# A change to a kernel

A Trainium2 kernel in raw Bass. Each change is traced through the code before it is run; then its result is given, and at the end why.

## The inputs

From the reference program:

~~~python
D_MODEL = 1024
BATCH = 1
SEQ = 2048
DEPTH = 1
DEC_BATCH = 8
DEC_SEQ = 8
PAST_LEN = 16384
PAGE_SIZE = 128
N_MIXERS = 2
SSM_WIDTH = D_MODEL // 2
SSM_GROUP = 16
SSM_GROUPS = SSM_WIDTH // SSM_GROUP
SSM_STATE = 64
SGU_WIDTH = D_MODEL
SGU_HEADS = 8
SGU_HEAD_DIM = SGU_WIDTH // SGU_HEADS
CHUNK = 128
N_EXPERT_GROUPS = 4
EXPERTS_PER_GROUP = 4
N_EXPERTS = N_EXPERT_GROUPS * EXPERTS_PER_GROUP
TOP_K = 2
D_EXPERT = D_MODEL // 4
EPS = 1e-6
kernel_name = "hybrid_s5_sgu_hmoe_step"
_drawn_inputs = setup_inputs
def setup_inputs(seed: int = 0) -> dict:
    key = jax.random.key(seed)
    ks = jax.random.split(key, 32)
    f32 = jnp.float32
    n = jnp.arange(SSM_STATE, dtype=f32)
    return {
        "x_prompt": _normal(ks[0], (BATCH, SEQ, D_MODEL), 1.0),
        "x_sample": _normal(ks[1], (DEC_BATCH, DEC_SEQ, D_MODEL), 1.0),
        "state_ssm_re": _normal(ks[2], (DEC_BATCH, SSM_GROUPS, SSM_STATE), 0.1),
        "state_ssm_im": _normal(ks[3], (DEC_BATCH, SSM_GROUPS, SSM_STATE), 0.1),
        "norm_mix": 1.0 + _normal(ks[4], (DEPTH, D_MODEL), 0.05),
        "norm_ffn": 1.0 + _normal(ks[5], (DEPTH, D_MODEL), 0.05),
        "norm_final": 1.0 + _normal(ks[6], (D_MODEL,), 0.05),
        "ssm_w_in": _normal(ks[7], (D_MODEL, SSM_WIDTH), D_MODEL ** -0.5),
        "ssm_lambda_re": -0.5 + _normal(ks[8], (SSM_GROUPS, SSM_STATE), 0.01),
        "ssm_lambda_im": math.pi * n[None, :] + _normal(ks[9], (SSM_GROUPS, SSM_STATE), 0.01),
        "ssm_log_step": jax.random.uniform(ks[10], (SSM_GROUPS,), f32, math.log(1e-3), math.log(1e-1)),
        "ssm_b_re": _normal(ks[11], (SSM_GROUPS, SSM_STATE, SSM_GROUP), (2 * SSM_GROUP) ** -0.5),
        "ssm_b_im": _normal(ks[12], (SSM_GROUPS, SSM_STATE, SSM_GROUP), (2 * SSM_GROUP) ** -0.5),
        "ssm_c_re": _normal(ks[13], (SSM_GROUPS, SSM_GROUP, SSM_STATE), (2 * SSM_STATE) ** -0.5),
        "ssm_c_im": _normal(ks[14], (SSM_GROUPS, SSM_GROUP, SSM_STATE), (2 * SSM_STATE) ** -0.5),
        "ssm_d": 1.0 + _normal(ks[15], (SSM_GROUPS, SSM_GROUP), 0.1),
        "ssm_w_out": _normal(ks[16], (SSM_WIDTH, 2 * D_MODEL), SSM_WIDTH ** -0.5),
        "sgu_w_in": _normal(ks[17], (D_MODEL, 2 * SGU_WIDTH), D_MODEL ** -0.5),
        "sgu_norm_g": 1.0 + _normal(ks[18], (SGU_WIDTH,), 0.05),
        "sgu_norm_b": _normal(ks[19], (SGU_WIDTH,), 0.02),
        "sgu_w_s": _normal(ks[20], (SGU_HEADS, CHUNK, CHUNK), CHUNK ** -0.5),
        "sgu_b_s": 1.0 + _normal(ks[21], (SGU_HEADS, CHUNK), 0.1),
        "sgu_w_out": _normal(ks[22], (SGU_WIDTH, D_MODEL), SGU_WIDTH ** -0.5),
        "moe_router_group": _normal(ks[23], (DEPTH, D_MODEL, N_EXPERT_GROUPS), D_MODEL ** -0.5),
        "moe_router_expert": _normal(ks[24], (DEPTH, D_MODEL, N_EXPERTS), D_MODEL ** -0.5),
        "moe_w_gate": _normal(ks[25], (DEPTH, N_EXPERTS, D_MODEL, D_EXPERT), D_MODEL ** -0.5),
        "moe_w_up": _normal(ks[26], (DEPTH, N_EXPERTS, D_MODEL, D_EXPERT), D_MODEL ** -0.5),
        "moe_w_down": _normal(ks[27], (DEPTH, N_EXPERTS, D_EXPERT, D_MODEL), D_EXPERT ** -0.5),
    }
def setup_inputs(seed=0):
    import zlib
    import numpy as np
    out = dict(_drawn_inputs(seed))
    spreads = {}
    factors = {}
    for name, (base, spread) in spreads.items():
        noise = np.random.default_rng([zlib.crc32(name.encode()), seed]).standard_normal(out[name].shape)
        drawn = base * np.exp(spread * noise) if base else spread * noise
        out[name] = jnp.asarray(drawn.astype(out[name].dtype))
    for name, factor in factors.items():
        out[name] = (out[name] * factor).astype(out[name].dtype)
    return out
~~~

## The kernel

This version passes the check below. Parts that the changes do not touch are left out, as marked.

~~~python
from contextlib import ExitStack
import concourse.bass as bass
from concourse import mybir
F32 = mybir.dt.float32
I32 = mybir.dt.int32
U32 = mybir.dt.uint32
F32R = mybir.dt.float32r
ALU = mybir.AluOpType
ACT = mybir.ActivationFunctionType
AX = mybir.AxisListType.X
ds = bass.ds
P = 128
D = 1024
SEQ, DECB, DECS = 2048, 8, 8
L = 8
NCH = DECB + SEQ // L
NP_CH = SEQ // L
NT = NCH * L
KD = D // P
W = 512
G, GC, ST = 32, 16, 64
PR = G // 2
CB = W // P
TT = -(-NT // P)
TF = NT // P
LAST = NT - TF * P
NG, NEG, NE = 4, 4, 16
DE = 256
SLOTS = (2 * NT + NE * (P - 1)) // P
EPS = 1e-6
INV_2PI = 0.15915494309189535
ROUND = 12582912.0
PI_HI, PI_MID, PI_LO = 6.28125, 0.0019350051879882812, 3.0199159819e-07
PI_IN = 3.1415925
RSQRT_SEED = 1597463007.0
EW = KD * 2 * DE + (DE // P) * D
CUTS, UP_CUTS = 3, 2
CW = EW // CUTS
FULL = 2 * NT // P
C_EXP, C_AT, C_NEXT, C_USED = (i * SLOTS for i in range(4))
SKIP = 1
NF = 4
def hybrid_kernel(nc, x_rows, x_cols, s0, par, b_in, c_in, d_in, gmix, gffn, gfin, w_in, w_out, w_route,
                  w_gu, w_dn, y_out, st_out):
    uD = nc.dram_tensor("u_by_step", (L, P, CB, NCH), F32, kind="Internal").ap()
    yD = nc.dram_tensor("y_by_block", (CB, P, 8, NCH), F32, kind="Internal").ap()
    x2D = nc.dram_tensor("x_sums", (NT + P, D), F32, kind="Internal").ap()
    xnD = nc.dram_tensor("x_normed", (NT, D), F32, kind="Internal").ap()
    outer = ExitStack()
    with outer:
        scope = [outer]
        def sb(name, shape, dt=F32):
            return scope[0].enter_context(nc.sbuf_tensor(name, shape, dt))
        def sem(name):
            return outer.enter_context(nc.semaphore(name))
        def cut(ap, n):
            return ap[0:n]
        pbig = outer.enter_context(nc.psum_tensor("pbig", [P, 8, 512], F32))
        ident = sb("ident", [P, P])
        ones = sb("ones", [P, P])
        upper = sb("upper", [P, P])
# ... lines 62 to 72 left out
        U = sb("U", [P, G, NCH])
        FO = sb("FO", [P, 2, PR, DECB + 1])
        mix = ExitStack()
        scope[0] = mix
        PAR = sb("PAR", [P, 3, PR])
        s0_sb = sb("s0_sb", [P, 2, PR, DECB])
        BC = sb("BC", [P, 4, PR, GC])
        d_sb = sb("d_sb", [P, G])
        gm_sb = sb("gm_sb", [P, KD])
        sm = sb("sm", [P, 10, PR])
        PW = sb("PW", [P, 3, L + 1, PR])
        PH = sb("PH", [P, 2, 8, PR])
        tq = sb("tq", [P, 2, PR * 4])
        BB = sb("BB", [P, 2, PR, GC])
        WT = sb("WT", [P, 2, PR, NP_CH])
        E = sb("E", [P, 2, PR, L * GC])
        CL = sb("CL", [P, 2, PR, (L + 1) * GC])
        T = sb("T", [P, G, L * GC])
# ... lines 91 to 96 left out
        AN = uT[1][:, :, :].rearrange("p b k -> p (b k)")[:, 0:5 * 9 * PR].rearrange("p (f l r) -> p f l r", f=5, l=9)
# ... lines 98 to 101 left out
        Kp = [sb(f"Kp{b}", [GC, 8, L * GC]) for b in range(2)]
        kd = sb("kd", [GC, 8, GC])
# ... lines 104 to 106 left out
        ES = [sb(f"ES{b}", [P, 2, P]) for b in range(2)]
        MZ = [sb(f"MZ{b}", [P, 2, 2, P]) for b in range(2)]
        NS = [sb(f"NS{b}", [P, 2, P]) for b in range(2)]
# ... lines 110 to 112 left out
        TS = [sb(f"TS{b}", [P, 2, P]) for b in range(2)]
# ... lines 114 to 137 left out
        WR = sb("WR", [P, 2 * EW])
        WH = sb("WH", [P, 2 * EW], F32R)
        WL = sb("WL", [P, 2 * EW], F32R)
# ... lines 141 to 147 left out
        EE = sb("EE", [P, TT, NG, NEG])
# ... lines 149 to 182 left out
        scope[0] = est
        fx = [sb(f"fx{b}", [P, D]) for b in range(NF)]
        fo = [sb(f"fo{b}", [P, D]) for b in range(NF)]
        fss = sb("fss", [P, NF])
        fnv = sb("fnv", [P, 2, NF])
        fj = sb("fj", [P, D])
        est.close()
        names = """par_in win_in con_in c_g1 c_pool dch w_scaled act_small pws_ready pool_chain cl_ready tabs_ready
            x_in0 x_in1 sq_done red_done ss_done var_done std_done um_done u_evac u_stored u_in
            k_done k_evac t_in t_zero tr_done mz_done v_done v_used es_done cp_done z_done scan_done turned_on sp_done k_full y_done gelu_done fo_done
            y_stored y_in dchb mz_zero st_stored
            wout_in w2_hi w2_lo ys_done ys_hi ys_lo a_done sig_done x2_done xn_done xr_in0 xr_in1 x2_st0 x2_st1 xn_st0 xn_st1 xt_done xt_evac rl_done rl_evac ssq_done dchc
            dchd dche exp_d cnt_done one_hot_done tbl_done ctl_done d_iota d_ready exp_in
            gat0 gat1 xgt_done xgt_evac xgt_lo gu_done h_done sl_done ht_done ht_evac hi_split lo_split dn_done dn_evac wts
acc_done spare_set f_in0 f_in1 f_in2 f_in3 f_sq f_out f_st0 f_st1 f_st2 f_st3 dchf f_std""".split()
        S = {n: sem(n) for n in names}
        block = outer.enter_context(nc.Block())
        def steps(eng, n, step):
            step(0, 0)
            step(1, 1)
            with eng.Fori(1, n // 2) as i:
                step(2 * i, 0)
                step(2 * i + 1, 1)
        def early(t, n=2):
            return isinstance(t, int) and t < n
        def used(eng, t):
            return eng.value_load(ctrl[0:1, ds(C_AT + t, 1)], min_val=0, max_val=EW) != SKIP
        class Chain:
            def __init__(self, eng, s):
                self.eng, self.s, self.n = eng, s, 0
            def __call__(self, ins):
                self.n += 1
                ins.then_inc(self.s, 1)
                self.eng.wait_ge(self.s, self.n)
        @block.sync
        def _(sp):
            for dst_, src in ((PAR[:, :, :], par), (s0_sb[:, :, :, :], s0), (BC[:, :, :, :], b_in),
                              (d_sb[:, :], d_in), (gm_sb[:, :], gmix)):
                sp.dma_start(dst_, src).then_inc(S["par_in"], 16)
            sp.dma_start(w1[:, :, :], w_in).then_inc(S["win_in"], 16)
            for j in range(2):
                sp.dma_start(xT[j][:, :, :], x_cols[j]).then_inc(S[f"x_in{j}"], 16)
            sp.dma_start(gf_b[:, :], gffn.partition_broadcast(P)).then_inc(S["con_in"], 16)
            sp.dma_start(gl_b[:, :], gfin.partition_broadcast(P)).then_inc(S["con_in"], 16)
            sp.dma_start(wr_sb[:, :, :], w_route).then_inc(S["con_in"], 16)
            for j in range(L):
                sp.wait_ge(S["u_evac"], CB * (j + 1))
                if j + 2 < L:
                    sp.wait_ge(S["sq_done"], j + 1)
                    sp.dma_start(xT[j % 2][:, :, :], x_cols[j + 2]).then_inc(S[f"x_in{j % 2}"], 16)
                sp.dma_start(uD[j], uT[j % 2][:, :, :]).then_inc(S["u_stored"], 16)
                sp.wait_ge(S["u_stored"], 16 * (j + 1))
                for cb in range(CB):
                    sp.dma_start(U[j * GC:(j + 1) * GC, cb * 8:(cb + 1) * 8, :],
                                 uD[j].rearrange("(g c) b k -> b c g k", c=GC)[cb]).then_inc(S["u_in"], 16)
                if j >= L - 4:
                    n = j - (L - 4)
                    sp.wait_ge(S["k_full"], n + 1)
                    sp.wait_ge(S["t_zero"], 1)
                    for i in range(L):
                        sp.dma_start(T[i * GC:(i + 1) * GC, n * 8:(n + 1) * 8, i * GC:L * GC],
                                     Kp[n % 2][:, :, 0:(L - i) * GC]).then_inc(S["t_in"], 16)
            sp.wait_ge(S["um_done"], CB * L)
            sp.wait_ge(S["tabs_ready"], 1)
            sp.wait_ge(S["t_in"], 16 * L * 4)
            sp.dma_start(w2[:, :, :], w_out).then_inc(S["wout_in"], 16)
            for cb in range(CB):
                sp.wait_ge(S["gelu_done"], 8 * (cb + 1))
                sp.dma_start(yD[cb], U[:, cb * 8:(cb + 1) * 8, :]).then_inc(S["y_stored"], 16)
                if cb == CB - 1:
                    sp.wait_ge(S["fo_done"], 2 * PR)
                    sp.wait_ge(S["y_done"], G)
                sp.wait_ge(S["y_stored"], 16 * (cb + 1))
                for g in range(8):
# ... lines 257 to 259 left out
            def c_load(t, b, rows=P):
                if not early(t):
                    sp.wait_ge(S["x2_done"], t - 1)
                sp.dma_start(cut(xr[b], rows)[:, :], x_rows[ds(t * P, rows), :]).then_inc(S[f"xr_in{b}"], 16)
            def c_store(t, b, rows=P):
                sp.wait_ge(S["x2_done"], t + 1)
                sp.dma_start(x2D[ds(t * P, rows), :], cut(x2[b], rows)[:, :]).then_inc(S[f"x2_st{b}"], 16)
                sp.wait_ge(S["xn_done"], t + 1)
                sp.dma_start(xnD[ds(t * P, rows), :], cut(xn[b], rows)[:, :]).then_inc(S[f"xn_st{b}"], 16)
# ... lines 269 to 293 left out
            def f_load(t, b, rows=P):
                sp.dma_start(cut(fx[b], rows)[:, :], x2D[ds(t * P, rows), :]).then_inc(S[f"f_in{b}"], 16)
            def f_store(t, b, rows=P):
                sp.wait_ge(S["f_out"], t + 1)
                sp.dma_start(y_out[ds(t * P, rows), :], cut(fo[b], rows)[:, :]).then_inc(S[f"f_st{b}"], 16)
# ... lines 299 to 314 left out
        def _(pool):
# ... lines 316 to 322 left out
            ch(pool.affine_select(out=upper[:, :], in_=upper[:, :], compare_op=ALU.is_gt, fill=0.0, base=0,
                                  pattern=[[1, P]], channel_multiplier=-1))
            pool.memset(T[:, :, :], 0.0).then_inc(S["t_zero"], 1)
            pool.wait_ge(S["pws_ready"], 1)
            def cmul(ore, oim, are, aim, bre, bim, ta, tb):
                ch(pool.tensor_tensor(ta, are, bre, ALU.mult))
                ch(pool.tensor_tensor(ore, aim, bim, ALU.mult))
                ch(pool.tensor_tensor(ore, ta, ore, ALU.subtract))
                ch(pool.tensor_tensor(ta, are, bim, ALU.mult))
                ch(pool.tensor_tensor(oim, aim, bre, ALU.mult))
                ch(pool.tensor_tensor(oim, ta, oim, ALU.add))
            m, hp = L + 1, PR // 2
            def v4(ap):
                return ap.rearrange("p r (d c) -> p r d c", c=GC)
            def over_c(ap, h):
                return ap[:, :, h].rearrange("p d r -> p r d").unsqueeze(3).to_broadcast([P, hp, m, GC])
            def over_d(ap, h):
                return ap[:, h, :].unsqueeze(2).to_broadcast([P, hp, m, GC])
            for h in (slice(0, hp), slice(hp, PR)):
                cre, cim = over_d(BC[:, 2, :, :], h), over_d(BC[:, 3, :, :], h)
# ... lines 343 to 353 left out
            for j in range(L):
                bre, bim = BB[:, 0, :, :], BB[:, 1, :, :]
                pre = PW[:, 0, L - 1 - j, :].unsqueeze(2).to_broadcast([P, PR, GC])
                pim = PW[:, 1, L - 1 - j, :].unsqueeze(2).to_broadcast([P, PR, GC])
                tj = p1[:, 0:PR * GC].rearrange("p (r c) -> p r c", c=GC)
                cmul(E[:, 0, :, j * GC:(j + 1) * GC], E[:, 1, :, j * GC:(j + 1) * GC], bre, bim, pre, pim, tj, None)
            ch(pool.memset(WT[:, 0, :, 0:1], 1.0))
            ch(pool.memset(WT[:, 1, :, 0:1], 0.0))
            for l in range(8):
                n = 1 << l
                for h in ((slice(0, PR),) if n < NP_CH // 2 else (slice(0, hp), slice(hp, PR))):
                    m = h.stop - h.start
                    pre = PH[:, 0, l, h].unsqueeze(2).to_broadcast([P, m, n])
                    pim = PH[:, 1, l, h].unsqueeze(2).to_broadcast([P, m, n])
                    tl = p1[:, 0:m * n].rearrange("p (r k) -> p r k", k=n)
                    cmul(WT[:, 0, h, n:2 * n], WT[:, 1, h, n:2 * n], WT[:, 0, h, 0:n], WT[:, 1, h, 0:n], pre, pim, tl, None)
            pre = PW[:, 0, L, :].unsqueeze(2).to_broadcast([P, PR, DECB])
            pim = PW[:, 1, L, :].unsqueeze(2).to_broadcast([P, PR, DECB])
            cmul(F0[:, 0, :, :], F0[:, 1, :, :], s0_sb[:, 0, :, :], s0_sb[:, 1, :, :], pre, pim,
                 p1[:, 0:PR * DECB].rearrange("p (r k) -> p r k", k=DECB), None)
            pool.memset(p1[:, 0:1], 0.0).then_inc(S["tabs_ready"], 1)
            pool.wait_ge(S["um_done"], CB * (L - 1))
            pool.wait_ge(S["sq_done"], L - 1)
            for b in range(2):
                pool.memset(MZ[b][:, :, :, :], 0.0).then_inc(S["mz_zero"], 1)
            pool.wait_ge(S["um_done"], CB * L)
            pool.wait_ge(S["u_evac"], CB * L)
            pool.wait_ge(S["u_stored"], 16 * L)
            for b in range(2):
                pool.memset(Sp[b][:, :, DECB:DECB + 1], 0.0).then_inc(S["mz_zero"], 1)
            pool.wait_ge(S["t_in"], 16 * L * 4)
            def b_copy(r, b):
                if not early(r):
                    pool.wait_ge(S["y_done"], 2 * r - 2)
                pool.tensor_copy(NS[b][:, :, :], CL[:, :, ds(r, 1), GC:(L + 1) * GC].rearrange("p a o k -> p a (o k)")).then_inc(S["cp_done"], 1)
                pool.tensor_copy(TS[b][:, :, :], T[:, ds(2 * r, 2), :]).then_inc(S["cp_done"], 1)
                pool.tensor_copy(Sp[b][:, :, 0:DECB], s0_sb[:, :, ds(r, 1), :].rearrange("p a o k -> p a (o k)")).then_inc(S["cp_done"], 1)
            def b_states(r, b):
                pool.wait_ge(S["turned_on"], 2 * r + 2)
                pool.tensor_tensor(Sp[b][:, 0, DECB + 1:NCH + 1], z[b][:, 0, :], r2[b][:, 1, :], ALU.subtract).then_inc(S["sp_done"], 1)
                pool.tensor_tensor(Sp[b][:, 1, DECB + 1:NCH + 1], z[b][:, 1, :], r2[b][:, 0, :], ALU.add).then_inc(S["sp_done"], 1)
                pool.wait_ge(S["sp_done"], 2 * r + 2)
                pool.tensor_copy(FO[:, :, ds(r, 1), DECB:DECB + 1].rearrange("p a o k -> p a (o k)"), Sp[b][:, :, NCH:NCH + 1]).then_inc(S["fo_done"], 2)
            for b in range(2):
                b_copy(b, b)
            for b in range(2):
                b_states(b, b)
            with pool.Fori(1, PR // 2) as i:
                for b in range(2):
                    b_copy(2 * i + b, b)
                for b in range(2):
                    b_states(2 * i + b, b)
            pool.wait_ge(S["y_in"], 16 * CB * 8)
            yflat = U[:, :, :].rearrange("p (b i) k -> p b (i k)", b=CB)
            def c_copy(t, b, rows=P):
                if not early(t):
                    pool.wait_ge(S["ys_lo"], t - 1)
                pool.tensor_copy(ys[b][:, :, 0:rows], yflat[:, :, ds(t * P, rows)]).then_inc(S["ys_done"], 1)
# ... lines 412 to 428 left out
            def gather(t):
                if t >= 2:
                    pool.wait_ge(S["xgt_done"], 2 * t - 2)
                pool.indirect_dma_start(xg[t % 2][:, :], None, xnD,
                                        bass.IndirectOffsetOnAxis(ap=token_of[:, t:t + 1], axis=0)).then_inc(S[f"gat{t % 2}"], 16)
            def scatter(t):
                pool.wait_ge(S["dn_evac"], t + 1)
                if t >= 1:
                    pool.wait_ge(S["acc_done"], 16 * t)
                pool.indirect_dma_start(x2D, bass.IndirectOffsetOnAxis(ap=sum_of[:, t:t + 1], axis=0), yo[t % 2][:, :], None,
                                        compute_op=ALU.add).then_inc(S["acc_done"], 16)
            def if_used(transfer, t):
                if t < FULL:
                    transfer(t)
                else:
                    with pool.If(used(pool, t)):
                        transfer(t)
# ... lines 446 to 452 left out
        def _(act):
# ... lines 454 to 461 left out
            def a_step(j, b):
                i = j // 2 if isinstance(j, int) else None
                act.wait_ge(S[f"x_in{b}"], 8 * (j - b) + 16)
                if not (isinstance(j, int) and j == 0):
                    act.wait_ge(S["red_done"], j)
                act.activation(sq[:, :, :], xT[b][:, :, :], ACT.Square).then_inc(S["sq_done"], 1)
                act.wait_ge(S["var_done"], j + 1)
                act.activation(rst[b][:, :], rst[b][:, :], ACT.Sqrt).then_inc(S["std_done"], 1)
            def k_out(n):
                act.wait_ge(S["k_done"], n + 1)
                if n >= 2:
                    act.wait_ge(S["t_in"], 16 * L * (n - 1))
                for h in range(2):
                    act.activation(Kp[n % 2][:, :, :].rearrange("c (r h) k -> c r h k", h=2)[:, :, h, :],
                                   pbig[0:GC, 6 + h, :].rearrange("p (g k) -> p g k", g=4), ACT.Copy).then_inc(S["k_evac"], 1)
            for j in range(L):
                a_step(j, j % 2)
                if j >= L - 4:
                    k_out(j - (L - 4))
            act.wait_ge(S["mz_zero"], 2)
            act.wait_ge(S["tabs_ready"], 1)
            def b_es(r, b):
                act.activation(ES[b][:, :, :], E[:, :, ds(r, 1), :].rearrange("p a o k -> p a (o k)"), ACT.Copy).then_inc(S["es_done"], 1)
            def b_mz(r, b, more=True):
                act.wait_ge(S["tr_done"], r + 1)
                if not early(r):
                    act.wait_ge(S["v_done"], r - 1)
                tr = pbig[:, 4 + 3 * b, 0:2 * P].rearrange("p (a m) -> p a m", a=2)
                act.activation(MZ[b][:, 0, :, 0:ST], tr[:, :, 0:ST], ACT.Copy).then_inc(S["mz_done"], 1)
                act.activation(MZ[b][:, 1, :, ST:P], tr[:, :, ST:P], ACT.Copy).then_inc(S["mz_done"], 1)
                if more:
                    b_es(r + 2, b)
            def b_gelu(r):
                for g in range(2):
                    act.wait_ge(S["y_done"], 2 * r + g + 1)
                    act.activation(U[:, ds(2 * r + g, 1), :].rearrange("p o k -> p (o k)"), pbig[:, 5 + g, 0:NCH],
                                   ACT.Gelu_apprx_tanh).then_inc(S["gelu_done"], 1)
            b_es(0, 0)
            b_es(1, 1)
            for r in range(6):
                b_mz(r, r % 2)
            b_gelu(0)
            b_gelu(1)
            with act.Fori(1, PR // 2 - 3) as i:
                for b in range(2):
                    b_mz(2 * i + (b + 4), b)
                for b in range(2):
                    b_gelu(2 * i + b)
            b_mz(PR - 2, 0, more=False)
# ... lines 511 to 513 left out
            act.wait_ge(S["wout_in"], 16)
            act.wait_ge(S["gelu_done"], G)
            act.wait_ge(S["fo_done"], 2 * PR)
            for n in (2, 3, 0, 1):
                c = slice(n * 512, (n + 1) * 512)
                act.activation(w2H[:, :, c], w2[:, :, c], ACT.Copy).then_inc(S["w2_hi"], 1)
            def c_y_hi(t, b, rows=P):
                act.wait_ge(S["ys_done"], t + 1)
                if not early(t):
                    act.wait_ge(S["a_done"], 4 * t - 4)
                act.activation(ysH[b][:, :, 0:rows], ys[b][:, :, 0:rows], ACT.Copy).then_inc(S["ys_hi"], 1)
            def c_gate(t, b, rows=P):
                if not early(t, 1):
                    act.wait_ge(S["x2_done"], t)
                for n in range(2):
                    act.wait_ge(S["a_done"], 4 * t + 3 + n)
                    act.activation(sg[0:rows, n * 512:(n + 1) * 512], pbig[0:rows, 2 + n, :], ACT.Sigmoid).then_inc(S["sig_done"], 1)
                act.wait_ge(S["x2_done"], t + 1)
                act.activation(junk[0:rows, :], x2[b][0:rows, :], ACT.Square, accum_out=ssq[0:rows, ds(t, 1)]).then_inc(S["ssq_done"], 1)
            def c_turned(t, rows=P):
                for n in range(2):
                    act.wait_ge(S["xt_done"], 2 * t + n + 1)
                    if n == 0 and not early(t, 1):
                        act.wait_ge(S["rl_done"], t)
                    act.activation(xnT[:, 4 * n:4 * n + 4, 0:rows],
                                   pbig[:, 4 + n, :].rearrange("p (a m) -> p a m", a=4)[:, :, 0:rows], ACT.Copy).then_inc(S["xt_evac"], 1)
            def c_routed(t, rows=P):
                act.wait_ge(S["rl_done"], t + 1)
                act.activation(logit[0:rows, ds(t, 1), :].rearrange("p o k -> p (o k)"), pbig[0:rows, 6, 0:20], ACT.Copy).then_inc(S["rl_evac"], 1)
# ... lines 543 to 579 left out
            def e_x(s, b):
                if not early(s):
                    act.wait_ge(S["gu_done"], s - 1)
                for n in range(2):
                    act.wait_ge(S["xgt_done"], 2 * s + n + 1)
                    act.activation(xgH[b][:, 4 * n:4 * n + 4, :], pbig[:, 4 + n, :].rearrange("p (a m) -> p a m", a=4), ACT.Copy).then_inc(S["xgt_evac"], 1)
            def e_silu(s, b):
                act.wait_ge(S["gu_done"], s + 1)
                if not early(s, 1):
                    act.wait_ge(S["h_done"], s)
                act.activation(sl[:, :], pbig[:, 6, 0:DE], ACT.Silu).then_inc(S["sl_done"], 1)
            def e_y(s, b, maybe=False):
                if maybe:
                    with act.If(used(act, s)):
                        e_y_out(s, b)
                    with act.Else():
                        act.wait_ge(S["dn_done"], s + 2)
                        act.wait_ge(S["dn_evac"], s)
                        act.nop().then_inc(S["dn_evac"], 1)
                else:
                    e_y_out(s, b)
            def e_y_out(s, b):
                act.wait_ge(S["dn_done"], s + 2)
                if not early(s):
                    act.wait_ge(S["acc_done"], 16 * s - 16)
                act.wait_ge(S["ctl_done"], 1)
                act.activation(yo[b][:, :].rearrange("p (a m) -> p a m", a=2), pbig[:, 0:2, :], ACT.Copy,
                               scale=cw_of[:, ds(s, 1)]).then_inc(S["dn_evac"], 1)
            def e_word(s):
                return act.value_load(ctrl[0:1, ds(C_NEXT + s, 1)], min_val=0, max_val=EW)
            def e_split(s, to, part):
                with act.If(to != SKIP):
                    if part == 0:
                        e = act.value_load(ctrl[0:1, ds(C_EXP + s, 1)], min_val=0, max_val=NE - 1)
                        act.wait_ge(S["wts"], e * 32 + 64)
                    if not early(s, 1):
                        act.wait_ge(S["dn_done"] if part else S["gu_done"], s + part)
                    act.wait_ge(S["ctl_done"], 1)
                    for c in (range(UP_CUTS), range(UP_CUTS, CUTS))[part]:
                        act.activation(WH[:, ds(to + c * CW, CW)], WR[:, ds(to + c * CW, CW)], ACT.Copy).then_inc(S["hi_split"], 1)
# ... lines 620 to 636 left out
            def four(i, maybe):
                to = e_word(4 * i + 2)
                for n in range(2, 6):
                    to = e_act(4 * i + n, n % 2, to, ahead=n < 5, maybe=maybe)
# ... lines 641 to 649 left out
            def f_norm(t, b, rows=P):
                act.wait_ge(S[f"f_in{b}"], 16 * (t // NF) + 16 if isinstance(t, int) else 4 * (t - b) + 16)
                act.activation(fj[0:rows, :], fx[b][0:rows, :], ACT.Square, accum_out=fss[0:rows, b:b + 1]).then_inc(S["f_sq"], 1)
                act.wait_ge(S["f_sq"], t + 1)
                if not early(t, NF):
                    act.wait_ge(S["f_out"], t - NF + 1)
                act.activation(fnv[0:rows, 0, b:b + 1], fss[0:rows, b:b + 1], ACT.Sqrt, scale=1.0 / D,
                               bias=epsc[0:rows, 0:1]).then_inc(S["f_std"], 1)
# ... lines 658 to 664 left out
        def _(pe):
            def k_groups(n):
                pe.wait_ge(S["cl_ready"], 1)
                if n >= 1:
                    pe.wait_ge(S["k_evac"], 2 * n)
                for h in range(2):
                    for q in range(4):
                        r = 4 * n + q
                        for a in range(2):
                            mm = pe.matmul(pbig[0:GC, 6 + h, q * P:(q + 1) * P], BB[h * ST:(h + 1) * ST, a, r, :],
                                           CL[h * ST:(h + 1) * ST, a, r, 0:L * GC], start=(a == 0), stop=(a == 1))
                mm.then_inc(S["k_done"], 1)
            pe.wait_ge(S["w_scaled"], KD)
            pe.wait_ge(S["c_pool"], 1)
            for j in range(L):
                b = j % 2
                if j >= L - 4:
                    k_groups(j - (L - 4))
                pe.wait_ge(S[f"x_in{b}"], 16 * (j // 2 + 1))
                for cb in range(CB):
                    if j >= 1:
                        pe.wait_ge(S["u_evac"], CB * (j - 1) + cb + 1)
                    for k in range(KD):
                        mm = pe.matmul(pbig[:, cb, 0:NCH], w1[:, k, cb * P:(cb + 1) * P], xT[b][:, k, :],
                                       start=(k == 0), stop=(k == KD - 1))
                    mm.then_inc(S["um_done"], 1)
                    if cb == 0:
                        pe.wait_ge(S["red_done"], j + 1)
                        pe.matmul(pbig[:, 4 + b, 0:NCH], ones[:, :], red[b][:, :], start=True, stop=True).then_inc(S["ss_done"], 1)
            pe.wait_ge(S["k_evac"], 8)
            pe.wait_ge(S["var_done"], L)
            def b_turn(r, b):
                pe.wait_ge(S["es_done"], r + 1)
                if not early(r):
                    pe.wait_ge(S["mz_done"], 2 * r - 2)
                for a in range(2):
                    mm = pe.transpose(pbig[:, 4 + 3 * b, a * P:(a + 1) * P], ES[b][:, a, :], ident[:, :])
                mm.then_inc(S["tr_done"], 1)
            def b_state(r, b):
                pe.wait_ge(S["mz_done"], 2 * r + 2)
                if not early(r):
                    pe.wait_ge(S["v_used"], r - 1)
                for a in range(2):
                    for g in range(2):
                        mm = pe.matmul(pbig[:, 2 * b + a, 0:NCH], MZ[b][:, g, a, :],
                                       U[:, ds(2 * r + g, 1), :].rearrange("p o k -> p (o k)"),
                                       start=(g == 0), stop=(g == 1))
                mm.then_inc(S["v_done"], 1)
            def b_out(r, b):
                pe.wait_ge(S["cp_done"], 3 * r + 3)
                pe.wait_ge(S["sp_done"], 2 * r + 2)
                for g in range(2):
                    if not early(r, 1):
                        pe.wait_ge(S["gelu_done"], 2 * r - 1 + g)
                    h = g * ST
                    out = pbig[:, 5 + g, 0:NCH]
                    pe.matmul(out, TS[b][:, g, :], U[:, ds(2 * r + g, 1), :].rearrange("p o k -> p (o k)"), start=True, stop=False)
                    pe.matmul(out, NS[b][h:h + ST, 0, :], Sp[b][h:h + ST, 0, 0:NCH], start=False, stop=False)
                    pe.matmul(out, NS[b][h:h + ST, 1, :], Sp[b][h:h + ST, 1, 0:NCH], start=False, stop=True).then_inc(S["y_done"], 1)
            def b_two(step, r):
                step(r, 0)
                step(r + 1, 1)
# ... lines 727 to 740 left out
            b_two(b_out, PR - 2)
            pe.wait_ge(S["gelu_done"], G)
            pe.wait_ge(S["con_in"], 48)
            def c_proj(t, b, ns, rows=P):
                if 2 in ns:
                    pe.wait_ge(S["ys_lo"], t + 1)
                for n in ns:
                    if early(t, 1):
                        pe.wait_ge(S["w2_lo"], (2, 3, 0, 1).index(n) + 1)
                    if not early(t, 1):
                        pe.wait_ge(S["sig_done" if n >= 2 else "x2_done"], 2 * t - 3 + n if n >= 2 else t)
                    for k in range(CB):
                        c = slice(n * 512, (n + 1) * 512)
# ... lines 754 to 757 left out
            def c_turn(t, b, rows=P):
                pe.wait_ge(S["xn_done"], t + 1)
                for n in range(2):
                    if not early(t, 1):
                        pe.wait_ge(S["xt_evac"], 2 * t - 1 + n)
                    for k in range(4):
                        mm = pe.transpose(pbig[:, 4 + n, k * P:k * P + rows], xn[b][0:rows, (4 * n + k) * P:(4 * n + k + 1) * P],
                                          ident[0:rows, 0:rows])
                    mm.then_inc(S["xt_done"], 1)
            def c_logit(t, rows=P):
                pe.wait_ge(S["xt_evac"], 2 * t + 2)
                if not early(t, 1):
                    pe.wait_ge(S["rl_evac"], t)
                for k in range(KD):
                    mm = pe.matmul(pbig[0:rows, 6, 0:20], xnT[:, k, 0:rows], wr_sb[:, k, :], start=(k == 0), stop=(k == KD - 1))
                mm.then_inc(S["rl_done"], 1)
            def c_step(t, b, rows=P, prev=2):
                c_proj(t, b, (2, 3), rows)
                if prev > 1:
                    c_logit(t - 2)
                c_proj(t, b, (0, 1), rows)
                if prev > 0:
                    c_turn(t - 1, 1 - b)
# ... lines 781 to 800 left out
            def e_turn(s, b, at=None):
                if at is None:
                    e_turn_rows(s, b)
                else:
                    with pe.If(at != SKIP):
                        e_turn_rows(s, b)
                    with pe.Else():
                        pe.wait_ge(S["xgt_lo"], 2 * s)
                        pe.nop().then_inc(S["xgt_done"], 2)
            def e_turn_rows(s, b):
                pe.wait_ge(S[f"gat{b}"], 8 * (s - b) + 16)
                for n in range(2):
                    if not early(s, 1):
                        pe.wait_ge(S["xgt_evac"], 2 * s - 1 + n)
                        pe.wait_ge(S["xgt_lo"], 2 * s - 1 + n)
                    for k in range(4):
                        mm = pe.transpose(pbig[:, 4 + n, k * P:(k + 1) * P], xg[b][:, (4 * n + k) * P:(4 * n + k + 1) * P], ident[:, :])
                    mm.then_inc(S["xgt_done"], 1)
# ... lines 819 to 831 left out
            def e_up_products(s, b, off):
                for k in range(KD):
                    w = ds(off + k * 2 * DE, 2 * DE)
                    pe.matmul(pbig[:, 6, :], xgH[b][:, k, :], WH[:, w], start=(k == 0), stop=False)
                    pe.matmul(pbig[:, 6, :], xgH[b][:, k, :], WL[:, w], start=False, stop=False)
                pe.wait_ge(S["xgt_lo"], 2 * s + 2)
                for k in range(KD):
                    mm = pe.matmul(pbig[:, 6, :], xgL[b][:, k, :], WH[:, ds(off + k * 2 * DE, 2 * DE)], start=False, stop=(k == KD - 1))
                mm.then_inc(S["gu_done"], 1)
            def e_hturn(s, b):
                pe.wait_ge(S["h_done"], s + 1)
                if not early(s, 1):
                    pe.wait_ge(S["ht_evac"], s)
                for k in range(2):
                    mm = pe.transpose(pbig[:, 7, k * P:(k + 1) * P], hh[b][:, k * P:(k + 1) * P], ident[:, :])
                mm.then_inc(S["ht_done"], 1)
# ... lines 848 to 860 left out
            def e_down_products(s, b, off):
                for n in range(2):
                    for k in range(2):
                        w = ds(off + (KD * 2 * DE + k * D + n * 512), 512)
                        pe.matmul(pbig[:, n, :], hTH[b][:, k, :], WH[:, w], start=(k == 0), stop=False)
                        pe.matmul(pbig[:, n, :], hTH[b][:, k, :], WL[:, w], start=False, stop=False)
                        mm = pe.matmul(pbig[:, n, :], hTL[b][:, k, :], WH[:, w], start=False, stop=(k == 1))
                mm.then_inc(S["dn_done"], 1)
            def words(s):
                return (pe.value_load(ctrl[0:1, ds(C_AT + s, 1)], min_val=0, max_val=EW),
                        pe.value_load(ctrl[0:1, ds(C_EXP + s, 1)], min_val=0, max_val=NE - 1))
            def e_step(s, b, before, last=False, maybe=False, turned=False):
                now = words(s)
                if before and not turned:
                    e_hturn(s - 1, 1 - b)
                e_up(s, b, *now, maybe)
                if not last:
                    e_turn(s + 1, 1 - b, words(s + 1)[0] if maybe else None)
                if before:
                    e_down(s - 1, 1 - b, *before, maybe)
                return now
# ... lines 882 to 884 left out
            def four(i, maybe):
                now = words(4 * i + 1)
                for n in range(2, 6):
                    now = e_step(4 * i + n, n % 2, now, maybe=maybe, turned=maybe and n == 2)
# ... lines 889 to 901 left out
        def _(dve):
# ... lines 903 to 931 left out
            def cmul(ore, oim, are, aim, bre, bim, ta, tb):
                ch(tt(ta, are, bre, ALU.mult))
                ch(tt(tb, aim, bim, ALU.mult))
                ch(tt(ore, ta, tb, ALU.subtract))
                ch(tt(ta, are, bim, ALU.mult))
                ch(tt(tb, aim, bre, ALU.mult))
                ch(tt(oim, ta, tb, ALU.add))
# ... lines 939 to 943 left out
            for lo in (1, 2, 4):
                def bc(a):
                    return PW[:, a, lo:lo + 1, :].to_broadcast([P, lo, PR])
                v0 = tq[:, 0, 0:lo * PR].rearrange("p (d r) -> p d r", r=PR)
                v1 = tq[:, 1, 0:lo * PR].rearrange("p (d r) -> p d r", r=PR)
# ... lines 949 to 961 left out
            ch(tt(q0, PW[:, 1, 1, :], lr, ALU.mult))
            ch(tt(q1, nr, li, ALU.mult))
            ch(tt(q0, q0, q1, ALU.subtract))
            ch(tt(ci, q0, den, ALU.mult))
            crb, cib = cr.unsqueeze(2).to_broadcast([P, PR, GC]), ci.unsqueeze(2).to_broadcast([P, PR, GC])
            bt0 = uT[0][:, 0, 0:PR * GC].rearrange("p (r c) -> p r c", c=GC)
            bt1 = uT[0][:, 1, 0:PR * GC].rearrange("p (r c) -> p r c", c=GC)
            cmul(BB[:, 0, :, :], BB[:, 1, :, :], BC[:, 0, :, :], BC[:, 1, :, :], crb, cib, bt0, bt1)
            dve.memset(sm[:, 9, :], 0.0).then_inc(S["pws_ready"], 1)
            for j in range(L):
                b = j % 2
                dve.wait_ge(S["sq_done"], j + 1)
                dve.tensor_reduce(red[b][:, :], sq[:, :, :].rearrange("p k n -> p n k"), AX, ALU.add).then_inc(S["red_done"], 1)
                dve.wait_ge(S["ss_done"], j + 1)
                ts(rst[b][:, :], pbig[:, 4 + b, 0:NCH], 1.0 / D, EPS, ALU.mult, ALU.add).then_inc(S["var_done"], 1)
                dve.wait_ge(S["std_done"], j + 1)
                ch(dve.reciprocal(rst[b][:, :], rst[b][:, :]))
                if j >= 2:
                    dve.wait_ge(S["u_stored"], 16 * (j - 1))
                for cb in range(CB):
                    dve.wait_ge(S["um_done"], CB * j + cb + 1)
                    tt(uT[b][:, cb, :], pbig[:, cb, 0:NCH], rst[b][:, :], ALU.mult).then_inc(S["u_evac"], 1)
                if j >= L - 4:
                    n = j - (L - 4)
                    ch(tt(kd[:, :, :], ident[0:GC, 0:GC].unsqueeze(1).to_broadcast([GC, 8, GC]),
                          d_sb[0:GC, n * 8:(n + 1) * 8].unsqueeze(2).to_broadcast([GC, 8, GC]), ALU.mult))
                    dve.wait_ge(S["k_evac"], 2 * n + 2)
                    tt(Kp[n % 2][:, :, 0:GC], Kp[n % 2][:, :, 0:GC], kd[:, :, :], ALU.add).then_inc(S["k_full"], 1)
            dve.wait_ge(S["tabs_ready"], 1)
            dve.wait_ge(S["u_stored"], 16 * L)
            dve.wait_ge(S["um_done"], CB * L)
            dve.wait_ge(S["mz_zero"], 4)
            def b_scans(i, first=False):
                pairs = [(2 * i + b, b) for b in range(2)]
                turn = [[WT[:, a:a + 1, ds(r, 1), :].rearrange("p a o k -> p a (o k)").to_broadcast([P, 2, NP_CH]) for a in range(2)]
                        for r, b in pairs]
                for r, b in pairs:
                    dve.wait_ge(S["v_done"], r + 1)
                    v = pbig[:, 2 * b:2 * b + 2, DECB:NCH]
                    if not first:
                        dve.wait_ge(S["turned_on"], 2 * r - 2)
                    tt(r1[b][:, :, :], v, turn[b][0], ALU.mult).then_inc(S["dchb"], 1)
                    if not first:
                        dve.wait_ge(S["sp_done"], 2 * r - 2)
                    tt(r2[b][:, :, :], v, turn[b][1], ALU.mult).then_inc(S["dchb"], 1)
                for r, b in pairs:
                    dve.wait_ge(S["dchb"], 2 * r + 2)
                    tt(FO[:, :, ds(r, 1), 0:DECB].rearrange("p a o k -> p a (o k)"), pbig[:, 2 * b:2 * b + 2, 0:DECB],
                       F0[:, :, ds(r, 1), :].rearrange("p a o k -> p a (o k)"), ALU.add).then_inc(S["v_used"], 1)
                    tt(z[b][:, 0, :], r1[b][:, 0, :], r2[b][:, 1, :], ALU.add).then_inc(S["z_done"], 1)
                    tt(z[b][:, 1, :], r1[b][:, 1, :], r2[b][:, 0, :], ALU.subtract).then_inc(S["z_done"], 1)
                for r, b in pairs:
                    dve.wait_ge(S["z_done"], 2 * r + 2)
                    mg = mag8[:, ds(r, 1)].to_broadcast([P, NP_CH])
                    for a in range(2):
                        dve.tensor_tensor_scan(r1[b][:, a, :], mg, z[b][:, a, :], 0.0, ALU.mult, ALU.add).then_inc(S["scan_done"], 1)
                for r, b in pairs:
                    dve.wait_ge(S["scan_done"], 2 * r + 2)
                    tt(z[b][:, :, :], r1[b][:, :, :], turn[b][0], ALU.mult).then_inc(S["turned_on"], 1)
                    tt(r2[b][:, :, :], r1[b][:, :, :], turn[b][1], ALU.mult).then_inc(S["turned_on"], 1)
            b_scans(0, first=True)
            with dve.Fori(1, PR // 2) as i:
                b_scans(i)
            dve.wait_ge(S["con_in"], 48)
            dve.wait_ge(S["gelu_done"], G)
            for m, n in enumerate((2, 3, 0, 1)):
                c = slice(n * 512, (n + 1) * 512)
                dve.wait_ge(S["w2_hi"], m + 1)
                tt(w2L[:, :, c], w2[:, :, c], w2H[:, :, c].bitcast(F32), ALU.subtract).then_inc(S["w2_lo"], 1)
            def c_y_lo(t, b, rows=P):
                dve.wait_ge(S["ys_hi"], t + 1)
                tt(ysL[b][:, :, 0:rows], ys[b][:, :, 0:rows], ysH[b][:, :, 0:rows].bitcast(F32), ALU.subtract).then_inc(S["ys_lo"], 1)
            NC = 12
            def c_mix(t, b, rows=P):
                at = [0]
                def lk(ins):
                    at[0] += 1
                    ins.then_inc(S["dchc"], 1)
                    dve.wait_ge(S["dchc"], NC * t + at[0])
# ... lines 1041 to 1076 left out
            def b4(ap):
                return ap.unsqueeze(2).to_broadcast(n3)
            def first_max(oh, src, mx, ta):
                dch(dve.tensor_reduce(mx, src, AX, ALU.max))
                dch(tt(ta, src, b4(mx), ALU.is_equal))
                dch(tt(ta, ta, desc[:, :].unsqueeze(1).to_broadcast(n3), ALU.mult))
                dch(dve.tensor_reduce(R1[11][:, :], ta, AX, ALU.max))
                dch(tt(oh, ta, b4(R1[11][:, :]), ALU.is_equal))
# ... lines 1085 to 1141 left out
                def over(ap, n):
                    return ap.unsqueeze(2).to_broadcast([P, TT, n])
# ... lines 1144 to 1155 left out
            def word(c):
                return ctrl[:, c:c + SLOTS]
# ... lines 1158 to 1176 left out
            def e_x_lo(s, b):
                for n in range(2):
                    dve.wait_ge(S["xgt_evac"], 2 * s + n + 1)
                    if n == 0 and not early(s):
                        dve.wait_ge(S["gu_done"], s - 1)
                    tt(xgL[b][:, 4 * n:4 * n + 4, :], pbig[:, 4 + n, :].rearrange("p (a m) -> p a m", a=4),
                       xgH[b][:, 4 * n:4 * n + 4, :].bitcast(F32), ALU.subtract).then_inc(S["xgt_lo"], 1)
            def e_h(s, b):
                dve.wait_ge(S["sl_done"], s + 1)
                if not early(s):
                    dve.wait_ge(S["ht_done"], s - 1)
                tt(hh[b][:, :], sl[:, :], pbig[:, 6, DE:2 * DE], ALU.mult).then_inc(S["h_done"], 1)
            def e_ht(s, b):
                dve.wait_ge(S["ht_done"], s + 1)
                if not early(s):
                    dve.wait_ge(S["dn_done"], s)
                ht = pbig[:, 7, 0:2 * P].rearrange("p (a m) -> p a m", a=2)
                dve.tensor_copy(hTH[b][:, :, :], ht).then_inc(S["dche"], 1)
                dve.wait_ge(S["dche"], s + 1)
                tt(hTL[b][:, :, :], ht, hTH[b][:, :, :].bitcast(F32), ALU.subtract).then_inc(S["ht_evac"], 1)
            def e_word(s):
                return dve.value_load(ctrl[0:1, ds(C_NEXT + s, 1)], min_val=0, max_val=EW)
            def e_split(s, to, part):
                with dve.If(to != SKIP):
                    e = dve.value_load(ctrl[0:1, ds(C_EXP + s, 1)], min_val=0, max_val=NE - 1)
                    for c in (range(UP_CUTS), range(UP_CUTS, CUTS))[part]:
                        dve.wait_ge(S["hi_split"], e * CUTS + (CUTS + c + 1))
                        dve.wait_ge(S["ctl_done"], 1)
                        w = ds(to + c * CW, CW)
                        tt(WL[:, w], WR[:, w], WH[:, w].bitcast(F32), ALU.subtract).then_inc(S["lo_split"], 1)
# ... lines 1207 to 1223 left out
            def four(i):
                to = e_word(4 * i + 2)
                for n in range(2, 6):
                    to = e_step(4 * i + n, n % 2, to, ahead=n < 5)
# ... lines 1228 to 1235 left out
            def f_scale(t, b, rows=P):
                dve.wait_ge(S["f_std"], t + 1)
                dve.reciprocal(fnv[0:rows, 1, b:b + 1], fnv[0:rows, 0, b:b + 1]).then_inc(S["dchf"], 1)
                dve.wait_ge(S["dchf"], t + 1)
                if not early(t, NF):
                    dve.wait_ge(S[f"f_st{b}"], 16 * (t // NF) if isinstance(t, int) else 4 * (t - b))
                stt(fo[b][0:rows, :], fx[b][0:rows, :], fnv[0:rows, 1, b:b + 1], gl_b[0:rows, :], ALU.mult, ALU.mult).then_inc(S["f_out"], 1)
            for b in range(NF):
# ... lines 1244 to 1248 left out
def kernel(**inputs):
# ... lines 1250 to 1253 left out
    def order(p, s):
        rows = np.concatenate([s.reshape(NCH - NP_CH, L, -1), p.reshape(NP_CH, L, -1)], 0)
        return np.ascontiguousarray(rows.transpose(1, 0, 2))
    def states(x):
        x = x.reshape(x.shape[:-2] + (PR, 2, ST))
        x = np.moveaxis(x, (-2, -1, -3), (0, 1, 2))
        x = x.reshape((P, PR) + x.shape[3:])
        return x
# ... lines 1262 to 1267 left out
    def chans(v):
        return v.reshape(PR, 2, ST, GC).transpose(1, 2, 0, 3).reshape(P, PR, GC)
# ... lines 1270 to 1285 left out
    ins = {k: nc.dram_tensor(f"in_{k}", v.shape, mybir.dt.from_np(v.dtype), kind="ExternalInput").ap()
           for k, v in arrays.items()}
    y_out = nc.dram_tensor("out_y", (NT, D), F32, kind="ExternalOutput").ap()
    st_out = nc.dram_tensor("out_st", (P, 2, PR, DECB + 1), F32, kind="ExternalOutput").ap()
# ... lines 1290 to 1299 left out
~~~

## The check

Each version is built for the chip and then run in the instruction-level simulator with its race detector on. The run must end, and the outputs must be finite and agree with the reference within bounds. A version can fail by a data race, a semaphore race, a deadlock, NaN or inf, wrong values, a read of memory that it has not written, or a refusal by the build. The simulator fills memory that was never written with NaN and refuses most reads of bytes that still belong to an earlier tile.

## Change 1, to the kernel above

~~~diff
--- before.py
+++ after.py
@@ -39,6 +39,7 @@
 FULL = 2 * NT // P
 C_EXP, C_AT, C_NEXT, C_USED = (i * SLOTS for i in range(4))
 SKIP = 1
+K_FROM = L - 3
 NF = 4
 def hybrid_kernel(nc, x_rows, x_cols, s0, par, b_in, c_in, d_in, gmix, gffn, gfin, w_in, w_out, w_route,
                   w_gu, w_dn, y_out, st_out):
@@ -189,7 +190,7 @@
         est.close()
         names = """par_in win_in con_in c_g1 c_pool dch w_scaled act_small pws_ready pool_chain cl_ready tabs_ready
             x_in0 x_in1 sq_done red_done ss_done var_done std_done um_done u_evac u_stored u_in
-            k_done k_evac t_in t_zero tr_done mz_done v_done v_used es_done cp_done z_done scan_done turned_on sp_done k_full y_done gelu_done fo_done
+            k_done k_evac t_in t_last_in t_zero tr_done mz_done v_done v_used es_done cp_done z_done scan_done turned_on sp_done k_full y_done gelu_done fo_done
             y_stored y_in dchb mz_zero st_stored
             wout_in w2_hi w2_lo ys_done ys_hi ys_lo a_done sig_done x2_done xn_done xr_in0 xr_in1 x2_st0 x2_st1 xn_st0 xn_st1 xt_done xt_evac rl_done rl_evac ssq_done dchc
             dchd dche exp_d cnt_done one_hot_done tbl_done ctl_done d_iota d_ready exp_in
@@ -225,6 +226,14 @@
             sp.dma_start(gf_b[:, :], gffn.partition_broadcast(P)).then_inc(S["con_in"], 16)
             sp.dma_start(gl_b[:, :], gfin.partition_broadcast(P)).then_inc(S["con_in"], 16)
             sp.dma_start(wr_sb[:, :, :], w_route).then_inc(S["con_in"], 16)
+            def toeplitz(n):
+                sp.wait_ge(S["k_full"], n + 1)
+                sp.wait_ge(S["t_zero"], 1)
+                if n >= 1:
+                    sp.wait_ge(S["t_in"], 16 * L * n)
+                for i in range(L):
+                    sp.dma_start(T[i * GC:(i + 1) * GC, n * 8:(n + 1) * 8, i * GC:L * GC],
+                                 Kp[n % 2][:, :, 0:(L - i) * GC]).then_inc(S["t_in" if n < 3 else "t_last_in"], 16)
             for j in range(L):
                 sp.wait_ge(S["u_evac"], CB * (j + 1))
                 if j + 2 < L:
@@ -235,16 +244,12 @@
                 for cb in range(CB):
                     sp.dma_start(U[j * GC:(j + 1) * GC, cb * 8:(cb + 1) * 8, :],
                                  uD[j].rearrange("(g c) b k -> b c g k", c=GC)[cb]).then_inc(S["u_in"], 16)
-                if j >= L - 4:
-                    n = j - (L - 4)
-                    sp.wait_ge(S["k_full"], n + 1)
-                    sp.wait_ge(S["t_zero"], 1)
-                    for i in range(L):
-                        sp.dma_start(T[i * GC:(i + 1) * GC, n * 8:(n + 1) * 8, i * GC:L * GC],
-                                     Kp[n % 2][:, :, 0:(L - i) * GC]).then_inc(S["t_in"], 16)
+                if j >= K_FROM:
+                    toeplitz(j - K_FROM)
+            toeplitz(3)
             sp.wait_ge(S["um_done"], CB * L)
             sp.wait_ge(S["tabs_ready"], 1)
-            sp.wait_ge(S["t_in"], 16 * L * 4)
+            sp.wait_ge(S["t_last_in"], 16 * L)
             sp.dma_start(w2[:, :, :], w_out).then_inc(S["wout_in"], 16)
             for cb in range(CB):
                 sp.wait_ge(S["gelu_done"], 8 * (cb + 1))
@@ -381,7 +386,7 @@
             pool.wait_ge(S["u_stored"], 16 * L)
             for b in range(2):
                 pool.memset(Sp[b][:, :, DECB:DECB + 1], 0.0).then_inc(S["mz_zero"], 1)
-            pool.wait_ge(S["t_in"], 16 * L * 4)
+            pool.wait_ge(S["t_in"], 16 * L * 3)
             def b_copy(r, b):
                 if not early(r):
                     pool.wait_ge(S["y_done"], 2 * r - 2)
@@ -398,6 +403,7 @@
                 b_copy(b, b)
             for b in range(2):
                 b_states(b, b)
+            pool.wait_ge(S["t_last_in"], 16 * L)
             with pool.Fori(1, PR // 2) as i:
                 for b in range(2):
                     b_copy(2 * i + b, b)
@@ -476,8 +482,8 @@
                                    pbig[0:GC, 6 + h, :].rearrange("p (g k) -> p g k", g=4), ACT.Copy).then_inc(S["k_evac"], 1)
             for j in range(L):
                 a_step(j, j % 2)
-                if j >= L - 4:
-                    k_out(j - (L - 4))
+                if j >= K_FROM:
+                    k_out(j - K_FROM)
             act.wait_ge(S["mz_zero"], 2)
             act.wait_ge(S["tabs_ready"], 1)
             def b_es(r, b):
@@ -498,6 +504,7 @@
                                    ACT.Gelu_apprx_tanh).then_inc(S["gelu_done"], 1)
             b_es(0, 0)
             b_es(1, 1)
+            k_out(3)
             for r in range(6):
                 b_mz(r, r % 2)
             b_gelu(0)
@@ -678,8 +685,8 @@
             pe.wait_ge(S["c_pool"], 1)
             for j in range(L):
                 b = j % 2
-                if j >= L - 4:
-                    k_groups(j - (L - 4))
+                if j >= K_FROM:
+                    k_groups(j - K_FROM)
                 pe.wait_ge(S[f"x_in{b}"], 16 * (j // 2 + 1))
                 for cb in range(CB):
                     if j >= 1:
@@ -691,6 +698,7 @@
                     if cb == 0:
                         pe.wait_ge(S["red_done"], j + 1)
                         pe.matmul(pbig[:, 4 + b, 0:NCH], ones[:, :], red[b][:, :], start=True, stop=True).then_inc(S["ss_done"], 1)
+            k_groups(3)
             pe.wait_ge(S["k_evac"], 8)
             pe.wait_ge(S["var_done"], L)
             def b_turn(r, b):
@@ -968,6 +976,13 @@
             bt1 = uT[0][:, 1, 0:PR * GC].rearrange("p (r c) -> p r c", c=GC)
             cmul(BB[:, 0, :, :], BB[:, 1, :, :], BC[:, 0, :, :], BC[:, 1, :, :], crb, cib, bt0, bt1)
             dve.memset(sm[:, 9, :], 0.0).then_inc(S["pws_ready"], 1)
+            def k_diagonal(n):
+                if n >= 1:
+                    dve.wait_ge(S["k_full"], n)
+                ch(tt(kd[:, :, :], ident[0:GC, 0:GC].unsqueeze(1).to_broadcast([GC, 8, GC]),
+                      d_sb[0:GC, n * 8:(n + 1) * 8].unsqueeze(2).to_broadcast([GC, 8, GC]), ALU.mult))
+                dve.wait_ge(S["k_evac"], 2 * n + 2)
+                tt(Kp[n % 2][:, :, 0:GC], Kp[n % 2][:, :, 0:GC], kd[:, :, :], ALU.add).then_inc(S["k_full"], 1)
             for j in range(L):
                 b = j % 2
                 dve.wait_ge(S["sq_done"], j + 1)
@@ -981,12 +996,9 @@
                 for cb in range(CB):
                     dve.wait_ge(S["um_done"], CB * j + cb + 1)
                     tt(uT[b][:, cb, :], pbig[:, cb, 0:NCH], rst[b][:, :], ALU.mult).then_inc(S["u_evac"], 1)
-                if j >= L - 4:
-                    n = j - (L - 4)
-                    ch(tt(kd[:, :, :], ident[0:GC, 0:GC].unsqueeze(1).to_broadcast([GC, 8, GC]),
-                          d_sb[0:GC, n * 8:(n + 1) * 8].unsqueeze(2).to_broadcast([GC, 8, GC]), ALU.mult))
-                    dve.wait_ge(S["k_evac"], 2 * n + 2)
-                    tt(Kp[n % 2][:, :, 0:GC], Kp[n % 2][:, :, 0:GC], kd[:, :, :], ALU.add).then_inc(S["k_full"], 1)
+                if j >= K_FROM:
+                    k_diagonal(j - K_FROM)
+            k_diagonal(3)
             dve.wait_ge(S["tabs_ready"], 1)
             dve.wait_ge(S["u_stored"], 16 * L)
             dve.wait_ge(S["um_done"], CB * L)
~~~

### Trace

1. The hunks, in order.
- `K_FROM = L - 3` is a Python constant, 5.
- Semaphore `t_last_in` is added to `names`.
- SP gains `toeplitz(n)`. It reads `Kp[n % 2]`, writes `T`, waits on `k_full`, `t_zero` and (n>=1) `t_in`, and increments `t_in` for n<3 and `t_last_in` for n=3. It is called at j=5,6,7 and after the loop.
- The wait before the `w2` load becomes `t_last_in` 128.
- Pool's wait before `b_copy` becomes `t_in` 384, with `t_last_in` 128 before its `Fori`.
- ACT runs `k_out` 0..2 at j=5..7, and `k_out(3)` after two `b_es`.
- PE runs `k_groups` 0..2 at j=5..7, and `k_groups(3)` after the loop (banks 6, 7).
- DVE gains `k_diagonal(n)` with a `k_full` wait, at j=5..7 and after the loop.

2. Do the groups match up? j - K_FROM gives 0, 1, 2 at j = 5, 6, 7 on all four engines, and each then calls 3 once. Final `k_done` is 4, `k_evac` 8, `k_full` 4. `T` groups n*8:(n+1)*8 cover 0..31. Closed.

3. Can the first trip stall? PE at j=5 issues `k_groups(0)` after `cl_ready`, then the U products. ACT finishes `a_step(5)`, whose `var_done` 6 needs the sum matmul that PE issues after `k_groups(0)`, not any later group. `k_out(0)` then waits `k_done` 1 and raises `k_evac` to 2. DVE evacuates u for j=5 and runs `k_diagonal(0)`, waiting `k_evac` 2, giving `k_full` 1. SP at j=5 has already issued the x load for j=7 before `toeplitz(0)`, so PE's next input does not hang on it. No cycle.

4. Middle trip, j=6. PE's `k_groups(1)` waits `k_evac` 2, from `k_out(0)`. ACT's `k_out(1)` has no `t_in` wait. DVE's `k_diagonal(1)` waits `k_full` 1, its own earlier increment. SP's `toeplitz(1)` waits `k_full` 2 and `t_in` 128, completed by `toeplitz(0)`. All are met by earlier work.

5. j=7. PE's `k_groups(2)` waits `k_evac` 4. ACT's `k_out(2)` waits `t_in` >= 16*8*1 = 128 before overwriting `Kp[0]`. Only `toeplitz(0)` can have produced the first 128, because `toeplitz(1)` issues after `sp.wait_ge(S["t_in"], 16 * L * n)`. SP then issues `toeplitz(2)` after `t_in` 256 and `k_full` 3. The Trainium skill's page on DMA warns that increments of several transfers in flight on one semaphore can fill a count early; here each batch is separated by the full count, so 128 and 256 each mean complete batches.

6. Last group on ACT. Does `k_out(3)`, behind `mz_zero` 2 and `tabs_ready`, form a cycle? Pool raises `mz_zero` to 2 after `um_done` 28 and `sq_done` 7, and `tabs_ready` earlier. None of these depends on group 3. `k_out(3)` waits `k_done` 4 and `t_in` 256. PE's `k_groups(3)` waits `k_evac` 6, given by `k_out(2)` before. `t_in` 256 needs `toeplitz(1)`, issued in SP's j=6. No cycle.

7. DVE and SP tails. `k_diagonal(3)` waits `k_full` 3 and `k_evac` 8, then raises `k_full` to 4. `toeplitz(3)` waits `k_full` 4 and `t_in` 384. DVE then reaches `b_scans(0)`, which needs `mz_zero` 4 from Pool. Pool's Sp memsets need `um_done` 32, `u_evac` 32 and `u_stored` 128, and the eighth store is issued before `toeplitz(2)`. Pool's `b_copy(0)`, `b_copy(1)` need `t_in` 384. `b_states(0)`, `b_states(1)` need `turned_on` up to 4, from `b_scans(0)`, which needs `v_done`, which PE gives once `k_evac` 8 holds and ACT has run `b_mz`. ACT's `b_mz` follows `k_out(3)`. Then `t_last_in` 128 depends only on `toeplitz(3)`. Nothing returns to Pool's loop.

8. PSUM. Banks 6 and 7 carry group 3 after the loop, where before they held it during j=7. PE waits `k_evac` 8 before `b_turn`, whose `4 + 3 * b` uses banks 4 and 7, and before `b_out` on 5 and 6. ACT's reads of banks 6 and 7 start after `k_done` 4, incremented on the last matmul; matmuls complete in program order. Bank 4/5 readers on DVE are covered by `var_done` L. No collision.

9. Is `T` read before group 3's data? Pool's `b_copy(0)` and `b_copy(1)` read `T[:, 0:2]` and `T[:, 2:4]`, inside n=0. `toeplitz(3)` writes groups 24:32, disjoint bytes. The loop's copies reach group 24 only at r=12, after `t_last_in` 128. Each value comes from 8 DMAs of 16, so 128 is exact. The zero-filled part comes from Pool's memset under `t_zero`.

10. `kd` and `Kp` reuse on DVE. `k_diagonal(n)` overwrites `kd`, read by the previous add; `dve.wait_ge(S["k_full"], n)` orders that. `ch` orders the kd write before the add. `Kp[1]` for n=3: the ACT overwrite follows `t_in` 256, hence after DMA n=1 read it, which itself followed DVE's add. Clean.

11. Does any B-phase buffer share bytes with `Kp` or `kd`, now that group 3 lives later? The scope lines between `kd` and `ES` are left out, so overlay is possible. MZ, ES, Sp's zero column and DVE's r1/z were already written without a wait on group 3's `Kp` reads, and that version passed the detector, so those bytes cannot be `Kp[1]`'s. NS and TS are the ones that lost their wait on group 3.
Sizes: ES 2048 + MZ 4096 + NS 2048 = 8192 bytes, under `xT[0]`'s 8*264*4 = 8448, which fits the `um_done` 28 / `sq_done` 7 waits. Adding Sp (4240), r1/r2/z (12288) and TS (2048) gives about 26.8 thousand bytes. `xT` (16896), `uT` (8448), `w1` (16384) and `sq` (8448), if they all precede Kp in that scope, put Kp beyond 50000. The placement rests on unseen lines, but nothing printed shows NS or TS reaching Kp. What more plausibly covers Kp is the 32 KiB `w2`, and its load waits `t_last_in` 128, itself after `k_full` 4, so `kd` is done too.

12. Correction to a possible worry in 11: operands of `k_groups(3)`. It reads `BB` and `CL`, declared in `mix` beside `T`; Pool's `b_copy` only reads `CL`. `ident` and `d_sb` are unwritten then. No conflict.

13. Stale counts: printed `t_in` waits are `k_out`'s, at most 256, `toeplitz`'s, at most 384, and Pool's 384; the total is 384. No printed line still asks for 512. The semaphore list stays under the 256 on the core, of which some are reserved. New instructions are the same forms as the old ones, so operand legality is unchanged.

14. Weighing: no printed line gives a cycle, an early read or a bank clash. The riskiest new access is Pool's TS/NS copy while group 3 is still in `Kp` and being written to `T`. On `T` it is closed by the disjoint group ranges and `pool.wait_ge(S["t_last_in"], 16 * L)`; on shared bytes it rests on the layout estimate. The forecast is a pass, with a data race as the residual.

Verdict before the run: it passes the check (chance of passing: 88 in 100).

### Result

The version passed the check.

## Why change 1 passed

A near version failed with a semaphore race:

~~~text
SemaphoreRace: Pool (I-752) waits for semaphore $125 t_in >= 384, which can be met by SP (I-153) (incremented it to 272), SP (I-154) (incremented it to 288), SP (I-155) (incremented it to 304), SP (I-156) (incremented it to 320), SP (I-157) (incremented it to 336), SP (I-158) (incremented it to 352), SP (I-159) (incremented it to 368), SP (I-160) (incremented it to 384) and also by SP (I-156) (incremented it to 320), SP (I-157) (incremented it to 336), SP (I-158) (incremented it to 352), SP (I-159) (incremented it to 368), SP (I-160) (incremented it to 384), SP (I-163) (incremented it to 400), SP (I-164) (incremented it to 416), SP (I-165) (incremented it to 432): on hardware the wait may pa [cut]
~~~

From that version to this one:

~~~diff
--- before.py
+++ after.py
@@ -191,5 +191,5 @@
         names = """par_in win_in con_in c_g1 c_pool dch w_scaled act_small pws_ready pool_chain cl_ready tabs_ready
             x_in0 x_in1 sq_done red_done ss_done var_done std_done um_done u_evac u_stored u_in
-            k_done k_evac t_in t_zero tr_done mz_done v_done v_used es_done cp_done z_done scan_done turned_on sp_done k_full y_done gelu_done fo_done
+            k_done k_evac t_in t_last_in t_zero tr_done mz_done v_done v_used es_done cp_done z_done scan_done turned_on sp_done k_full y_done gelu_done fo_done
             y_stored y_in dchb mz_zero st_stored
             wout_in w2_hi w2_lo ys_done ys_hi ys_lo a_done sig_done x2_done xn_done xr_in0 xr_in1 x2_st0 x2_st1 xn_st0 xn_st1 xt_done xt_evac rl_done rl_evac ssq_done dchc
@@ -230,7 +230,9 @@
                 sp.wait_ge(S["k_full"], n + 1)
                 sp.wait_ge(S["t_zero"], 1)
+                if n >= 1:
+                    sp.wait_ge(S["t_in"], 16 * L * n)
                 for i in range(L):
                     sp.dma_start(T[i * GC:(i + 1) * GC, n * 8:(n + 1) * 8, i * GC:L * GC],
-                                 Kp[n % 2][:, :, 0:(L - i) * GC]).then_inc(S["t_in"], 16)
+                                 Kp[n % 2][:, :, 0:(L - i) * GC]).then_inc(S["t_in" if n < 3 else "t_last_in"], 16)
             for j in range(L):
                 sp.wait_ge(S["u_evac"], CB * (j + 1))
@@ -248,5 +250,5 @@
             sp.wait_ge(S["um_done"], CB * L)
             sp.wait_ge(S["tabs_ready"], 1)
-            sp.wait_ge(S["t_in"], 16 * L * 4)
+            sp.wait_ge(S["t_last_in"], 16 * L)
             sp.dma_start(w2[:, :, :], w_out).then_inc(S["wout_in"], 16)
             for cb in range(CB):
@@ -402,5 +404,5 @@
             for b in range(2):
                 b_states(b, b)
-            pool.wait_ge(S["t_in"], 16 * L * 4)
+            pool.wait_ge(S["t_last_in"], 16 * L)
             with pool.Fori(1, PR // 2) as i:
                 for b in range(2):
~~~

The place most easily broken is Pool's early `pool.wait_ge(S["t_in"], 16 * L * 3)`, which lets `b_copy` read `T` while the last group may still be loading. The near version asked for the same 384, but all four groups incremented `t_in` and `toeplitz(3)` did not wait for group 2.

Its message shows I-153 to I-160 taking `t_in` from 256 to 384 (the first of them to 272). The alternative leaves out I-153, I-154 and I-155 and fills the count with I-163, I-164 and I-165, which take `t_in` to 400, 416 and 432, past the 384 of the first three groups, so they are the first transfers of `toeplitz(3)`. So 384 did not prove that three groups had landed. The rule comes from the message, and the Trainium skill's DMA page agrees: transfers in flight that share a semaphore can fill a count early.

Here `then_inc(S["t_in" if n < 3 else "t_last_in"], 16)` makes 3 * 8 * 16 = 384 the total of `t_in`. Also, `sp.wait_ge(S["t_in"], 16 * L * n)` holds group 3 until 384. By the code either line closes this wait; each alone is not run. The same added wait holds groups 1 and 2, so `k_out`'s thresholds of 128 and 256 mean whole groups.

Group 3 has its own full count, 128, awaited before the `w2` load and Pool's `Fori`. The original Pool wait was safe because 512 was its total.

The trace in hindsight. The forecast was right. Step 5 decided it by separating the batches on `t_in`; steps 7, 9 and 13 add `toeplitz(3)` behind 384, the disjoint `T` groups and the total of 384. The trace never applied this explicitly to Pool's 384, where the near version failed.

Step 11 is false in "NS and TS are the ones that lost their wait on group 3". `b_copy` also writes `Sp[b][:, :, 0:DECB]`, and `b_states` writes `Sp[b][:, 0, DECB + 1:NCH + 1]` and its twin; all stood behind 512 before.

Step 11's placement also rested on left-out declarations, as it said. The pass shows that the simulator found no race over shared bytes, but does not confirm the estimated layout and settles nothing about the chip.

To carry over. When a wait on a shared DMA semaphore is lowered from the final total to an intermediate count, check that later transfers cannot increment that semaphore before the count is reached, through a wait before their issue or a semaphore of their own.
